# A change to a kernel

A Trainium2 kernel in Tile. Each change is traced through the code before it is run; then its result is given, and at the end why.

## The inputs

From the reference program:

~~~python
D_MODEL = 1024
BATCH = 1
SEQ = 256
DEPTH = 1
N_MIXERS = 2
EPS = 1e-6
ATT_Q_HEADS = 16
ATT_KV_HEADS = 4
ATT_GROUP = ATT_Q_HEADS // ATT_KV_HEADS
ATT_HEAD_DIM = 64
WINDOW = 128
ATT_BLOCK = 128
REL_BUCKETS = 32
REL_MAX_DIST = 128
RET_HEADS = 4
RET_QK_DIM = D_MODEL // RET_HEADS
RET_V_DIM = 2 * RET_QK_DIM
RET_CHUNK = 128
ROPE_BASE = 10000.0
FFN_HIDDEN = -(-8 * D_MODEL // (3 * 256)) * 256
DEPTH_2 = 2
GRID_W = 64
CTX_LEN = 256
LN_EPS = 1e-5
HEAD_DIM = 64
N_HEADS_A = D_MODEL // (2 * HEAD_DIM)
V_DIM = 2 * HEAD_DIM
QK_W = N_HEADS_A * 2 * HEAD_DIM
V_W = N_HEADS_A * V_DIM
ATTN_OUT = V_W
ATTN_SCALE = HEAD_DIM ** -0.5
Q_BLOCK = 128
ROPE_AXIS_PAIRS = HEAD_DIM // 4
CHUNK = 128
SGU_GROUPS = 4
SGU_W = D_MODEL // 2
SGU_GC = SGU_W // SGU_GROUPS
AB_IN = 2 * QK_W + V_W + 2 * SGU_W
AB_OUT = ATTN_OUT + SGU_W
AB_SPLITS = [QK_W, 2 * QK_W, 2 * QK_W + V_W, 2 * QK_W + V_W + SGU_W]
POOL_WINDOWS = (2, 4, 8, 16)
N_POOL_GROUPS = len(POOL_WINDOWS)
P_HEADS = 8
def setup_inputs(seed=0):
    out = dict(first_inputs(seed))
    for name, value in second_inputs(seed + 1).items():
        if name != "x":
            out[name + "_2"] = value
    return out
def setup_inputs(seed=0):
    import zlib
    import numpy as np
    out = dict(_drawn_inputs(seed))
    spreads = {}
    factors = {'att_sink': 64.0,
     'mix_norm_pre': 3.535,
     'mix_norm_post': 2.702,
     'ffn_norm_post': 3.246,
     'ada_b_2': 2.995,
     'diff_lam_2': 5.476,
     'diff_norm_g_2': 23.652,
     'sgu_ln_g_2': 22.225,
     'sgu_ln_b_2': 45.488,
     'sgu_b_2': 7.431,
     'pool_scale_2': 4.878}
    for name, (base, spread) in spreads.items():
        noise = np.random.default_rng([zlib.crc32(name.encode()), seed]).standard_normal(out[name].shape)
        drawn = base * np.exp(spread * noise) if base else spread * noise
        out[name] = __import__('jax').numpy.asarray(drawn.astype(out[name].dtype))
    for name, factor in factors.items():
        out[name] = (out[name] * factor).astype(out[name].dtype)
    return out
~~~

## The kernel

This version passes the check below. Parts that the changes do not touch are left out, as marked.

~~~python
import math
from contextlib import ExitStack
import numpy as np
import concourse.bass as bass
import concourse.tile as tile
from concourse import mybir
from concourse._compat import with_exitstack
F32 = mybir.dt.float32
F32R = mybir.dt.float32r
F16 = mybir.dt.float16
I32 = mybir.dt.int32
U32 = mybir.dt.uint32
AF = mybir.ActivationFunctionType
OP = mybir.AluOpType
AX = mybir.AxisListType.X
P = 128
D = 1024
KD = 8
NTOK = 256
FFT = 22
EPS = 1e-6
LN_EPS = 1e-5
ALPHA = 4.0 ** 0.25
LAM_INIT = 0.8 - 0.6 * math.exp(-0.3 * 0)
NEG = -3.0e38
GSC = 16384.0
PAIRS = [(a, 16 // (a + 1)) for a in range(16)]
NCAND = sum(n for _, n in PAIRS)
C_MPRE, C_MPOST, C_FPRE, C_FPOST = 0, 8, 16, 24
C_AB1, C_AB2 = 32, 80
C_LNG, C_LNB = 176, 208
C_DNG, C_SGUB, C_PSC = 240, 241, 245
NCOLS = 253
K_ID, K_REV, K_COS, K_SIN, K_CAND = 0, 128, 256, 384, 512
NK = 512 + 64
LOOK = 2
class _Weights:
    def __init__(self, plan, load, split):
        self.plan, self.load, self.split = plan, load, split
        self.raw, self.parts = {}, {}
        self.loaded = self.done = self.used = 0
    def load_to(self, n):
        while self.loaded < min(n, len(self.plan)):
            self.raw[self.loaded] = self.load(self.plan[self.loaded][1])
            self.loaded += 1
    def split_to(self, n):
        while self.done < min(n, len(self.plan)):
            self.load_to(self.done + 1)
            r = self.raw.pop(self.done)
            self.parts[self.done] = self.split(r, self.plan[self.done][2])
            self.done += 1
            self.load_to(self.done + LOOK)
    def ahead(self, n):
        self.split_to(self.used + n)
    def use(self, key, look=LOOK):
        assert self.plan[self.used][0] == key, (self.plan[self.used][0], key)
        self.split_to(self.used + 1 + look)
        w = self.parts.pop(self.used)
        self.used += 1
        return w
def _plan(t):
    p = [(("q", j), t["att_q"][j], None) for j in range(8)]
    p += [(("o", k), t["att_o"][k], None) for k in range(8)]
    for j in range(FFT):
        p += [(("fi", j, z), t["ffn_in"][z * FFT + j], None) for z in range(2)]
    p += [(("fo", k), t["ffn_out"][k], None) for k in range(FFT)]
    for g in AB_ORDER:
        p += [(("ab", g, k), t["ab_in"][g, k], None) for k in range(4)]
    p += [(("abo", k), t["ab_out"][k], BIG[AB_OUT_ORDER.index(k) % 2] if k in AB_OUT_ORDER[-TAIL:] else None) for k in AB_OUT_ORDER]
    for li in range(2):
        if li == 1:
            p += [(("pi", k), t["pool_in"][k], "pool" if k == 0 else None) for k in range(8)]
            p += [(("pg", k), t["pool_grp"][k], "big") for k in range(2)]
            p += [(("po", k), t["pool_out"][k], BIG[k % 2] if k >= 8 - TAIL else None) for k in range(8)]
        p += [(("wq", li, g), t["wq"][li, g], "pool" if g in Q_POOL else None) for g in range(16)]
        def u(a, b):
            return [(("u", li, e), t["u"][li, e], "pool" if e in U_POOL or e in U_POOL0 else None) for e in range(a, b)]
        def v(a, b, offload=()):
            return [(("v", li, e), t["v"][li, e], "pool" if e in offload else BIG[e % 2] if e >= P - TAIL else None) for e in range(a, b)]
        p += u(0, 112) + v(0, 16) + u(112, 128) + v(16, 64, V_POOL) + v(64, 128)
    return p
TAIL = 4
NEXT = 3
BIG = ("big", "big")
AB_ORDER = (2, 0, 6, 7, 3, 4, 1, 5)
AB_OUT_ORDER = (8, 9, 10, 11, 0, 1, 2, 3, 4, 5, 6, 7)
Q_POOL = (0, 9, 12, 15)
U_POOL0 = (2, 5, 8, 11, 14)
U_POOL = tuple(range(65, 112, 6))
V_POOL = tuple(range(16, 62, 2))
@with_exitstack
def tile_two_blocks(ctx: ExitStack, tc: tile.TileContext, t: dict, taps=None):
    nc = tc.nc
    ctx.enter_context(nc.allow_non_contiguous_dma(reason="bias table and small rows"))
    taps = taps or {}
    const = ctx.enter_context(tc.tile_pool(name="const", bufs=1))
    p_t4 = ctx.enter_context(tc.tile_pool(name="t4", bufs=4))
    p_raw = ctx.enter_context(tc.tile_pool(name="raw", bufs=5))
    p_hi = ctx.enter_context(tc.tile_pool(name="hi", bufs=3))
    p_lo = ctx.enter_context(tc.tile_pool(name="lo", bufs=3))
    p_h = ctx.enter_context(tc.tile_pool(name="hT", bufs=1))
    p_big = ctx.enter_context(tc.tile_pool(name="big", bufs=7))
    p_s1 = ctx.enter_context(tc.tile_pool(name="s1", bufs=5))
    p_sm = ctx.enter_context(tc.tile_pool(name="sm", bufs=16))
    p_c8 = ctx.enter_context(tc.tile_pool(name="c8", bufs=6))
    p_pk = ctx.enter_context(tc.tile_pool(name="pk", bufs=1))
    ps_mm = ctx.enter_context(tc.tile_pool(name="mm", bufs=8, space=bass.MemoryType.PSUM))
    p_dr = ctx.enter_context(tc.tile_pool(name="dr", bufs=1, space=bass.MemoryType.DRAM))
    ctx.enter_context(tc.manual_schedule())
    adma = nc.scalar.dma_start
    vec, act, pool, pe, dma = nc.vector, nc.scalar, nc.gpsimd, nc.tensor, nc.sync.dma_start
    def tap(name, src, view=None):
        if name in taps:
            dma(out=taps[name] if view is None else view(taps[name]), in_=src)
    def tap_acc(name, acc):
        if name in taps:
            for i in range(4):
                y = s1(512)
                vec.tensor_copy(out=y, in_=acc[i])
                tap(name, y, lambda a, i=i: a[i // 2 * P:i // 2 * P + P, i % 2 * 512:i % 2 * 512 + 512])
    def mm(shape):
        n = int(np.prod(shape[1:]))
        v = ps_mm.tile([P, 512], F32, tag="mm", name="mm")[:, 0:n]
        return v.rearrange("p (a b) -> p a b", b=shape[2]) if len(shape) == 3 else v
    def t4(n=1024, dt=F32):
        b = p_t4.tile([P, 1024], F32, tag="t4", name="t4")
        return (b if dt == F32 else b.bitcast(dt))[:, 0:n]
    def s1(n=256, dt=F32):
        return p_s1.tile([P, 512], dt, tag="s1", name="s1")[:, 0:n]
    def sm(n):
        return p_sm.tile([P, 16], F32, tag="sm", name="sm")[:, 0:n]
    def c8():
        return p_c8.tile([P, 8], F32, tag="c8", name="c8")
    def big(dt=F32):
        return p_big.tile([P, 4096], dt, tag="big", name="big")
    def big_T(dt, n=16):
        b = big(dt).rearrange("p (k n) -> p k n", n=NTOK)
        return [b[:, i * n:(i + 1) * n, :] for i in range(16 // n)]
    def hT_tiles():
        return (p_h.tile([P, KD, NTOK], F32R, tag="hTh", name="hTh"),
                p_h.tile([P, KD, NTOK], F32R, tag="hTl", name="hTl"))
    def chunks_of(x):
        return [x[:, i // 2, (i % 2) * 512:(i % 2) * 512 + 512] for i in range(4)]
    def load(src):
        r = p_raw.tile([P, 1024], F32, tag="raw", name="raw")
        dma(out=r, in_=src)
        return r
    def hilo(src, hi, lo, eng=None):
        act.activation(out=hi, in_=src, func=AF.Copy)
        (eng or vec).tensor_tensor(out=lo, in0=src, in1=hi.bitcast(F32), op=OP.subtract)
    spare = []
    def split(r, eng):
        if eng and "big" in eng:
            if not spare:
                b = big(F32R).rearrange("p (z c) -> p z c", z=4)
                spare.extend([(b[:, 0], b[:, 1]), (b[:, 2], b[:, 3])])
            hi, lo = spare.pop(0)
        else:
            hi = p_hi.tile([P, 1024], F32R, tag="hi", name="hi")
            lo = p_lo.tile([P, 1024], F32R, tag="lo", name="lo")
        hilo(r, hi, lo, pool if eng and "pool" in eng else vec)
        return hi, lo
    W = _Weights(_plan(t), load, split)
    def mm3(out, parts):
        n = len(parts)
        for i, (sh, sl, mh, ml) in enumerate(parts):
            pe.matmul(out, lhsT=sh, rhs=mh, start=(i == 0), stop=False)
            pe.matmul(out, lhsT=sh, rhs=ml, start=False, stop=False)
            pe.matmul(out, lhsT=sl, rhs=mh, start=False, stop=(i == n - 1))
    def gemm_t(out, w, hT):
        wh, wl = [x.rearrange("p (k c) -> p k c", c=P) for x in w]
        mm3(out, [(wh[:, k, :], wl[:, k, :], hT[0][:, k, :], hT[1][:, k, :]) for k in range(KD)])
    def gemm_n(acc, sT, w, first, last, halves=(0, 1)):
        (sh, sl), (wh, wl) = sT, w
        cs = [slice(c * 512, c * 512 + 512) for c in range(2)]
        for hf in halves:
            o = acc[hf * 2:hf * 2 + 2]
            tk = slice(hf * P, hf * P + P)
            for c in range(2):
                pe.matmul(o[c], lhsT=sh[:, tk], rhs=wh[:, cs[c]], start=first, stop=False)
            for c in range(2):
                pe.matmul(o[c], lhsT=sh[:, tk], rhs=wl[:, cs[c]], start=False, stop=False)
            for c in range(2):
                pe.matmul(o[c], lhsT=sl[:, tk], rhs=wh[:, cs[c]], start=False, stop=last)
    def ramp(left, tail):
        if tail < TAIL:
            return LOOK if left > tail else left
        return min(left + NEXT - 1, LOOK + max(0, tail + 4 - left))
    def gemm_rows(acc, sTs, keys, first=True, pumps=0, tail=2):
        n = len(sTs)
        for k in range(n - tail):
            gemm_n(acc, sTs[k], W.use(keys[k], ramp(n - k, tail)), first and k == 0, False)
            pump(pumps)
        return [(sTs[k], W.use(keys[k], ramp(n - k, tail))) for k in range(n - tail, n)]
    def gemm_tail(acc, tail, hf):
        tk = slice(hf * P, hf * P + P)
        for c in range(2):
            cs = slice(c * 512, c * 512 + 512)
            for i, ((sh, sl), (wh, wl)) in enumerate(tail):
                o = acc[hf * 2 + c]
                pe.matmul(o, lhsT=sh[:, tk], rhs=wh[:, cs], start=False, stop=False)
                pe.matmul(o, lhsT=sh[:, tk], rhs=wl[:, cs], start=False, stop=False)
                pe.matmul(o, lhsT=sl[:, tk], rhs=wh[:, cs], start=False, stop=(i == len(tail) - 1))
    fill_q = []
    credit = [0.0]
    def fill(budget):
        credit[0] = min(credit[0] + budget, 3.0) if fill_q else 0.0
        while fill_q and credit[0] > 0:
            c, f = fill_q.pop(0)
            f()
            credit[0] -= c
    def fill_all():
        while fill_q:
            fill_q.pop(0)[1]()
    pending = []
    def pump(n):
        while n > 0 and pending:
            try:
                next(pending[0])
                n -= 1
            except StopIteration:
                pending.pop(0)
    def drain():
        pump(10 ** 6)
    mods = [const.tile([P, 48], F32, name=f"mod{i}") for i in range(4)]
# ... lines 226 to 241 left out
    def silu_row(row):
        act.activation(out=row, in_=row, func=AF.Silu)
        return row
    def row_of(col8):
        out = t4()
        for q in range(2):
            b = mm([P, 4, P])
            for i in range(4):
                pe.matmul(b[:, i, :], lhsT=col8[:, q * 4 + i:q * 4 + i + 1].to_broadcast([P, P]), rhs=ident,
                          start=True, stop=True)
            act.activation(out=out[:, q * 512:q * 512 + 512], in_=b.rearrange("p a b -> p (a b)"), func=AF.Copy)
        return out
    def row_dma(src):
        r = t4()
        dma(out=r, in_=src.partition_broadcast(P))
        return r
    def cmul(a, b):
        o = c8()
        vec.tensor_tensor(out=o, in0=a, in1=b, op=OP.mult)
        return o
    def fold(sc, sh, g=None, b=None):
        s = c8()
        if g is None:
            vec.tensor_scalar(out=s, in0=sc, scalar1=1.0, scalar2=None, op0=OP.add)
            return s, sh
        vec.scalar_tensor_tensor(out=s, in0=sc, scalar=1.0, in1=g, op0=OP.add, op1=OP.mult)
        if b is None:
            return s, sh
        o = c8()
        vec.scalar_tensor_tensor(out=o, in0=sc, scalar=1.0, in1=b, op0=OP.add, op1=OP.mult)
        vec.tensor_tensor(out=o, in0=o, in1=sh, op=OP.add)
        return s, o
    def ln_fold(li, mod):
        o = li * 16
        return fold(mod[:, 32:40], mod[:, 24:32], cols[:, C_LNG + o:C_LNG + o + 8], cols[:, C_LNB + o:C_LNB + o + 8])
    def T_banks(qs=range(4)):
        return {q: mm([P, 2, NTOK]) for q in qs}
    def T_half(bs, src, hf):
        for q, b in bs.items():
            for i in range(2):
                dc = q * 2 + i
                pe.transpose(b[:, i, hf * P:hf * P + P], src[:, hf, dc * P:dc * P + P], ident)
    def T_out(bs, sc, sh, dst, tapname=None, on_vec=(1, 3)):
        for q, b in bs.items():
            f = s1(512).rearrange("p (a b) -> p a b", b=NTOK)
            for i in range(2):
                dc = q * 2 + i
                a, o = sc[:, dc:dc + 1], sh[:, dc:dc + 1]
                if q in on_vec:
                    vec.tensor_scalar(out=f[:, i, :], in0=b[:, i, :], scalar1=a, scalar2=o, op0=OP.mult, op1=OP.add)
                else:
                    act.activation(out=f[:, i, :], in_=b[:, i, :], func=AF.Identity, scale=a, bias=o)
            if tapname:
                tap(tapname, f, lambda a, q=q: a[:, q * 2:q * 2 + 2, :])
            hilo(f, dst[0][:, q * 2:q * 2 + 2, :], dst[1][:, q * 2:q * 2 + 2, :])
    def T_part(bs, fs, q, hf, sc, sh, dst, e1, e2, e3):
        f, tk = fs[q].rearrange("p (a b) -> p a b", b=NTOK), slice(hf * P, hf * P + P)
        for i in range(2):
            a, o = sc[:, q * 2 + i:q * 2 + i + 1], sh[:, q * 2 + i:q * 2 + i + 1]
            if e1 is act:
                act.activation(out=f[:, i, tk], in_=bs[q][:, i, tk], func=AF.Identity, scale=a, bias=o)
            elif e1:
                e1.tensor_scalar(out=f[:, i, tk], in0=bs[q][:, i, tk], scalar1=a, scalar2=o, op0=OP.mult, op1=OP.add)
        hi, lo = [d[:, 2 * q:2 * q + 2, tk] for d in dst]
        if e2:
            e2.activation(out=hi, in_=f[:, :, tk], func=AF.Copy)
        if e3:
            e3.tensor_tensor(out=lo, in0=f[:, :, tk], in1=hi.bitcast(F32), op=OP.subtract)
    def rsqrt(out, var, eps, mul=1.0):
        n = out.shape[-1]
        v = sm(n)
        vec.tensor_scalar(out=v, in0=var, scalar1=mul, scalar2=eps, op0=OP.mult, op1=OP.add)
        pool.tensor_tensor(out=out, in0=v, in1=mhalf[:, 0:n], op=OP.pow)
    def rms_scale(chunks):
        ss = sm(2)
        for i in range(2):
            act.activation(out=s1(512), in_=chunks[i], func=AF.Square, scale=D ** -0.5, accum_out=ss[:, i:i + 1])
        v = sm(1)
        vec.scalar_tensor_tensor(out=v, in0=ss[:, 0:1], scalar=EPS, in1=ss[:, 1:2], op0=OP.add, op1=OP.add)
        r = sm(1)
        pool.tensor_tensor(out=r, in0=v, in1=mhalf[:, 0:1], op=OP.pow)
        return r
    def rms_mul(src, dst, hf, r):
        c, d = [chunks_of(z)[hf * 2:hf * 2 + 2] for z in (src, dst)]
        act.activation(out=d[0], in_=c[0], func=AF.Copy, scale=r)
        vec.tensor_scalar(out=d[1], in0=c[1], scalar1=r, scalar2=None, op0=OP.mult)
    def rms_half(src, dst, hf):
        rms_mul(src, dst, hf, rms_scale(chunks_of(src)[hf * 2:hf * 2 + 2]))
    def rms_rows(acc, row, hf):
        r = rms_scale(acc[hf * 2:hf * 2 + 2])
        y = [s1(512) for _ in range(2)]
        for i in range(2):
            vec.tensor_tensor(out=y[i], in0=acc[hf * 2 + i], in1=row[:, i * 512:i * 512 + 512], op=OP.mult)
        return y, r
    def rms_residual(yr, X, hf):
        y, r = yr
        for i, x in enumerate(chunks_of(X)[hf * 2:hf * 2 + 2]):
            vec.scalar_tensor_tensor(out=x, in0=y[i], scalar=r, in1=x, op0=OP.mult, op1=OP.add)
    def ln_stats(src):
        n = src.shape[-1]
        k = n // 512
        st_ = p_c8.tile([P, 2, 6], F32, tag="st", name="st")
        for i in range(k):
            vec.bn_stats(out=st_[:, i, :], in_=src[:, i * 512:i * 512 + 512])
        mv = sm(2)
        vec.bn_aggr(out=mv, in_=st_[:, 0:k, :])
        r = sm(1)
        rsqrt(r, mv[:, 1:2], LN_EPS)
        return mv[:, 0:1], r
    def ln_acc(acc, grow, X, i, stats):
        x, c = chunks_of(X)[i], i % 2
        tmp = s1(512)
        vec.tensor_tensor(out=tmp, in0=acc[i], in1=grow[:, c * 512:c * 512 + 512], op=OP.mult)
        vec.scalar_tensor_tensor(out=x, in0=x, scalar=ALPHA, in1=tmp, op0=OP.mult, op1=OP.add)
        vec.bn_stats(out=stats[:, c, :], in_=x)
    def ln_scale(stats):
        mv, r = sm(2), sm(1)
        vec.bn_aggr(out=mv, in_=stats)
        rsqrt(r, mv[:, 1:2], LN_EPS)
        return mv[:, 0:1], r
    def ln_shift(mu, r):
        nb = sm(1)
        vec.scalar_tensor_tensor(out=nb, in0=mu, scalar=-1.0, in1=r, op0=OP.mult, op1=OP.mult)
        return r, nb
    def ln_norm(X, n, i, rn, eng):
        x, o, (r, nb) = chunks_of(X)[i], chunks_of(n)[i], rn
        if eng is act:
            act.activation(out=o, in_=x, func=AF.Identity, scale=r, bias=nb)
        else:
            eng.tensor_scalar(out=o, in0=x, scalar1=r, scalar2=nb, op0=OP.mult, op1=OP.add)
    def new_stats():
        return p_c8.tile([P, 2, 6], F32, tag="st", name="st")
    def T_last(bs, fs, out):
        for q, e in ((0, (act, None, None)), (1, (vec, None, None)), (0, (None, act, vec)), (1, (None, act, None)),
                     (3, (vec, None, None)), (1, (None, None, vec)), (2, (act, act, vec)), (3, (None, act, vec))):
            T_part(bs, fs, q, 1, *out, *e)
    def T_room():
        b = big()
        return [b[:, 512 * q:512 * q + 512] for q in range(4)]
    def ln_last(acc, tail, grow, X, n, lgrow, lbrow, store):
        st_ = [new_stats() for _ in range(2)]
        xc, nn = chunks_of(X), chunks_of(n)
        def aff(i, eng, part):
            row = (lgrow, lbrow)[part][:, i % 2 * 512:i % 2 * 512 + 512]
            eng.tensor_tensor(out=xc[i], in0=(nn, xc)[part][i], in1=row, op=(OP.mult, OP.add)[part])
            if part:
                store(i, xc[i])
        gemm_tail(acc, tail, 0)
        ln_acc(acc, grow, X, 0, st_[0])
        ln_acc(acc, grow, X, 1, st_[0])
        rn = ln_shift(*ln_scale(st_[0]))
        for i in range(2):
            ln_norm(X, n, i, rn, act)
        gemm_tail(acc, tail, 1)
        ln_acc(acc, grow, X, 2, st_[1])
        aff(0, pool, 0)
        aff(0, pool, 1)
        aff(1, pool, 0)
        ln_acc(acc, grow, X, 3, st_[1])
        mu, r = ln_scale(st_[1])
        aff(1, pool, 1)
        for i in (2, 3):
            s = slice(i % 2 * 512, i % 2 * 512 + 512)
# ... lines 405 to 409 left out
    def ln_residual(acc, tail, grow, X, n, out, mid=None):
        st_ = [new_stats() for _ in range(2)]
        gemm_tail(acc, tail, 0)
        ln_acc(acc, grow, X, 0, st_[0])
        ln_acc(acc, grow, X, 1, st_[0])
# ... lines 415 to 417 left out
        ln_norm(X, n, 1, rn, act)
        bs = T_banks()
        gemm_tail(acc, tail, 1)
        T_half(bs, n, 0)
        ln_acc(acc, grow, X, 2, st_[1])
        fs = T_room()
        T_part(bs, fs, 0, 0, *out, act, act, pool)
        ln_acc(acc, grow, X, 3, st_[1])
        q1 = ln_scale(st_[1])
        T_part(bs, fs, 1, 0, *out, act, act, pool)
        T_part(bs, fs, 2, 0, *out, vec, None, None)
        rn = ln_shift(*q1)
        ln_norm(X, n, 3, rn, act)
        ln_norm(X, n, 2, rn, vec)
        T_part(bs, fs, 3, 0, *out, vec, None, None)
        T_part(bs, fs, 2, 0, *out, None, act, pool)
        T_part(bs, fs, 3, 0, *out, None, act, pool)
        if mid:
            mid(0)
        T_half(bs, n, 1)
        T_last(bs, fs, out)
        if mid:
            mid(1)
    def affine(X, n, lgrow, lbrow, engines):
        for i, (xc, nn) in enumerate(zip(chunks_of(X), chunks_of(n))):
            s = slice((i % 2) * 512, (i % 2) * 512 + 512)
            e = engines[i]
            e.tensor_tensor(out=xc, in0=nn, in1=lgrow[:, s], op=OP.mult)
            e.tensor_tensor(out=xc, in0=xc, in1=lbrow[:, s], op=OP.add)
    cols = const.tile([P, NCOLS], F32, name="cols")
    kst = const.tile([P, NK], F32, name="kst")
    xn = big().rearrange("p (z s d) -> p z s d", z=2, s=2)
    X, N = xn[:, 0], xn[:, 1]
    xspill = p_dr.tile([NTOK, D], F32, name="xspill")
    crow = t4()
    dma(out=crow, in_=t["c"].partition_broadcast(P))
    mhalf = const.tile([P, 2], F32, name="mhalf")
# ... lines 455 to 462 left out
    def kv_load(k):
        dma(out=kvw[:, k * 1024:k * 1024 + 1024], in_=t["att_kv"][k])
# ... lines 465 to 480 left out
    rb = const.tile([32, 16], F32, name="rb")
    sink = const.tile([P, 16], F32, name="sink")
    oh = t4(512)
    msk = t4(512)
    btab = p_dr.tile([16, 512], F32, name="btab")
# ... lines 486 to 491 left out
    pe.matmul(b[0:16, :], lhsT=rb, rhs=oh[0:32, :], start=True, stop=True)
    bs = T_banks()
    for hf in range(2):
        rms_half(X, N, hf)
        T_half(bs, N, hf)
        next(first)
    vec.tensor_tensor(out=msk[0:16, :], in0=b[0:16, :], in1=msk[0:16, :], op=OP.add)
    dma(out=btab, in_=msk[0:16, :])
    hT = hT_tiles()
    B2 = big()
    qT = B2[:, 0:2048].rearrange("p (j n) -> p j n", n=NTOK)
# ... lines 503 to 505 left out
    acc = [mm([P, 512]) for _ in range(2)]
    s1c = const.tile([P, 8], F32, name="s1c")
    for k2 in range(4):
# ... lines 509 to 511 left out
        vec.scalar_tensor_tensor(out=s1c[:, j:j + 2], in0=mod1[:, 8 + j:10 + j], scalar=1.0,
                                 in1=cols[:, C_MPRE + j:C_MPRE + j + 2], op0=OP.add, op1=OP.mult)
        T_out({k2: bs[k2]}, s1c, mod1[:, 0:8], hT, "h1", ())
        wh, wl = split(kvw[:, k2 * 1024:k2 * 1024 + 1024], None)
        for kk in range(2):
            k = j + kk
            w = slice(kk * 512, kk * 512 + 512)
            for hf in range(2):
                tk = slice(hf * P, hf * P + P)
                pe.matmul(acc[hf], lhsT=hT[0][:, k, tk], rhs=wh[:, w], start=(k == 0), stop=False)
                pe.matmul(acc[hf], lhsT=hT[0][:, k, tk], rhs=wl[:, w], start=False, stop=False)
                pe.matmul(acc[hf], lhsT=hT[1][:, k, tk], rhs=wh[:, w], start=False, stop=(k == 7))
    for _ in first:
        pass
# ... lines 526 to 531 left out
    def q_tile(j):
        b = mm([P, NTOK])
        gemm_t(b, W.use(("q", j), 1), hT)
        act.activation(out=qT[:, j, :], in_=b, func=AF.Copy, scale=0.125)
    for hf in range(2):
# ... lines 537 to 546 left out
    act.activation(out=vR, in_=b, func=AF.Copy)
    pending.append(ada(t["ada1"], crow, mod1, C_AB1, range(16, 40)))
    oTh, oTl = big_T(F32R, 8)
    pT_all = big()
    pT_buf = [pT_all[:, 512 * i:512 * i + 512].rearrange("p (s q) -> p s q", q=NTOK) for i in range(8)]
# ... lines 552 to 566 left out
        vec.tensor_reduce(out=m, in_=lg, axis=AX, op=OP.max)
        nm = sm(2)
        vec.tensor_scalar(out=nm, in0=m, scalar1=sk, scalar2=-1.0, op0=OP.max, op1=OP.mult)
        st["l", u] = lg, nm, sk
    def a_exp(u):
        lg, nm, sk = st.pop(("l", u))
        dn = sm(4)
        for hf in range(2):
            act.activation(out=lg[:, hf, :], in_=lg[:, hf, :], func=AF.Exp, bias=nm[:, hf:hf + 1],
                           accum_out=dn[:, hf:hf + 1])
        act.activation(out=dn[:, 2:4], in_=nm, func=AF.Exp, bias=sk)
        st["e", u] = lg, dn
    def a_norm(u):
        lg, dn = st.pop(("e", u))
        rc = sm(2)
        vec.tensor_tensor(out=rc, in0=dn[:, 0:2], in1=dn[:, 2:4], op=OP.add)
        vec.reciprocal(out=rc, in_=rc)
        vec.tensor_scalar(out=lg[:, 0, :], in0=lg[:, 0, :], scalar1=rc[:, 0:1], scalar2=None, op0=OP.mult)
        act.activation(out=lg[:, 1, :], in_=lg[:, 1, :], func=AF.Copy, scale=rc[:, 1:2])
        st["p", u] = lg
    def a_transpose(u):
        lg = st.pop(("p", u))
        b = mm([P, 2, NTOK])
        for s in range(2):
            for hf in range(2):
                pe.transpose(b[:, s, hf * P:hf * P + P], lg[:, hf, s * P:s * P + P], ident)
        pT = pT_buf[u % 8]
        act.activation(out=pT, in_=b, func=AF.Copy)
        st["t", u] = pT
    def a_values(u):
        j, par = divmod(u, 2)
        pT = st.pop(("t", u))
        if par == 0:
            st["o", j] = mm([P, NTOK])
        o = st["o", j]
        kvh = 2 * (j // 4) + par
        for s in range(2):
            pe.matmul(o[64 * par:64 * par + 64, :], lhsT=vR[:, s, kvh * 64:kvh * 64 + 64], rhs=pT[:, s, :],
                      start=(s == 0), stop=(s == 1))
    def a_out(j):
        hilo(st.pop(("o", j)), oTh[:, j, :], oTl[:, j, :])
    acc_o = []
    def o_tile(k):
        if k == 0:
            acc_o.extend(mm([P, 512]) for _ in range(4))
        gemm_n(acc_o, (oTh[:, k, :], oTl[:, k, :]), W.use(("o", k)), k == 0, False)
    for u in range(16 + 5):
        if u == 12:
            prow_c = cmul(mod1[:, 16:24], cols[:, C_MPOST:C_MPOST + 8])
        if 0 <= u - 1 < 16:
            a_norm(u - 1)
        if u < 16:
            a_scores(u)
        if u >= 5 and u % 2 == 1 and (u - 5) // 2 < 8:
            a_out((u - 5) // 2)
        if u % 2:
            W.ahead(2)
        if 0 <= u - 2 < 16:
            a_transpose(u - 2)
        if 0 <= u - 3 < 16:
            a_values(u - 3)
        if u < 16:
            a_exp(u)
        if u % 2 == 0 and u // 2 + 1 < 8:
            q_tile(u // 2 + 1)
        if u >= 16:
            o_tile(u - 16)
        pump(2 if u in (13, 17, 20) else 1)
    acc = acc_o
    prow = row_of(prow_c)
    tail = gemm_rows(acc, [(oTh[:, k, :], oTl[:, k, :]) for k in range(5, 8)], [("o", k) for k in range(5, 8)], False)
    bs = T_banks()
    gemm_tail(acc, tail, 0)
    gemm_tail(acc, tail, 1)
    yr = [rms_rows(acc, prow, 0)]
    rms_residual(yr[0], X, 0)
    drain()
    s2c, b2c = fold(mod1[:, 32:40], mod1[:, 24:32], cols[:, C_FPRE:C_FPRE + 8])
    yr.append(rms_rows(acc, prow, 1))
    r0 = rms_scale(chunks_of(X)[0:2])
    rms_residual(yr[1], X, 1)
    rms_mul(X, N, 0, r0)
    T_half(bs, N, 0)
    r1 = rms_scale(chunks_of(X)[2:4])
    W.ahead(1)
    rms_mul(X, N, 1, r1)
    T_half(bs, N, 1)
    W.ahead(2)
    tap("x1a", X, lambda a: a.rearrange("(s p) d -> p s d", p=P))
    hT = hT_tiles()
    T_out(bs, s2c, b2c, hT)
    cT = big_T(F32R, 8)
    CB = big()
    rp = [CB[:, 512 * i:512 + 512 * i] for i in range(4)]
    crow2 = CB[:, 2048:3072]
    ccrow = CB[:, 3072:4096]
    dma(out=ccrow, in_=t["c_ctx"].partition_broadcast(P))
    dma(out=crow2, in_=t["c_2"].partition_broadcast(P))
    for hf in range(2):
        dma(out=N[:, hf, :], in_=t["ctx"][hf * P:hf * P + P, :])
    mod2, mod3, modc = mods[1], mods[2], mods[3]
    pending.append(ada(t["ada2"][0], ccrow, modc, C_AB2, range(0, 16)))
    pending.append(ada(t["ada1"], crow, mod1, C_AB1, range(40, 48)))
    pending.append(ada(t["ada2"][0], crow2, mod2, C_AB2, range(0, 48)))
    uh, ul = big_T(F32R)[0], big_T(F32R)[0]
    uh2, ul2 = big_T(F32R, 8)
    uT = [(uh[:, j, :], ul[:, j, :]) if j < 16 else (uh2[:, j - 16, :], ul2[:, j - 16, :]) for j in range(FFT)]
    def ff_post(j, b):
        a = s1()
        act.activation(out=a, in_=b[:, 0, :], func=AF.Silu)
        u = s1()
        vec.tensor_tensor(out=u, in0=a, in1=b[:, 1, :], op=OP.mult)
        hilo(u, uT[j][0], uT[j][1])
    prev = None
    for j in range(FFT):
        b = mm([P, 2, NTOK])
        gemm_t(b[:, 0, :], W.use(("fi", j, 0)), hT)
        if j == 0:
            silu_row(ccrow)
            silu_row(crow2)
        if prev is not None:
            ff_post(*prev)
        pump(2 if j % 4 == 3 else 1)
        gemm_t(b[:, 1, :], W.use(("fi", j, 1)), hT)
        prev = (j, b)
        if j == 16:
            sc, sh = fold(modc[:, 8:16], modc[:, 0:8])
        if j >= 18:
            bs = T_banks([j - 18])
            for hf in range(2):
                T_half(bs, N, hf)
            T_out(bs, sc, sh, cT)
    ff_post(*prev)
    acc = [mm([P, 512]) for _ in range(4)]
    for k in range(FFT - 4):
        gemm_n(acc, uT[k], W.use(("fo", k)), k == 0, False)
        pump(1 if k % 4 else 0)
    prow = row_of(cmul(mod1[:, 40:48], cols[:, C_FPOST:C_FPOST + 8]))
    tail = gemm_rows(acc, uT[-4:], [("fo", k) for k in range(FFT - 4, FFT)], False, 1)
    sc, sh = fold(mod2[:, 8:16], mod2[:, 0:8])
    gemm_tail(acc, tail, 0)
    gemm_tail(acc, tail, 1)
    bs = T_banks()
    yr = rms_rows(acc, prow, 0)
    rms_residual(yr, X, 0)
    T_half(bs, X, 0)
    yr = rms_rows(acc, prow, 1)
    W.ahead(1)
    rms_residual(yr, X, 1)
    T_half(bs, X, 1)
    W.ahead(2)
    tap("block1", X, lambda a: a.rearrange("(s p) d -> p s d", p=P))
    hT = hT_tiles()
    T_out(bs, sc, sh, hT, "ab_hx")
    QB = big()
    qT = QB[:, 0:2048].rearrange("p (h n) -> p h n", n=NTOK)
# ... lines 723 to 726 left out
    lam = const.tile([P, 4], F32, name="lam")
    def rope(o, hf):
# ... lines 729 to 735 left out
        vec.tensor_tensor(out=tb[:, 0], in0=bb, in1=sn, op=OP.mult)
        vec.tensor_tensor(out=tb[:, 1], in0=a, in1=sn, op=OP.mult)
        vec.tensor_tensor(out=r3[:, :, 0, :], in0=a, in1=cs, op=OP.mult)
        vec.tensor_tensor(out=r3[:, :, 1, :], in0=bb, in1=cs, op=OP.mult)
        pool.tensor_tensor(out=r3[:, :, 0, :], in0=r3[:, :, 0, :], in1=tb[:, 0], op=OP.subtract)
        pool.tensor_tensor(out=r3[:, :, 1, :], in0=r3[:, :, 1, :], in1=tb[:, 1], op=OP.add)
        return r
    def nat_T(r, dst):
        b = mm([P, 4, P])
        for i in range(4):
            pe.transpose(b[:, i, :], r[:, i * P:i * P + P], ident)
        act.activation(out=dst, in_=b, func=AF.Copy)
    todo = []
    def do_next():
        if todo:
            todo.pop(0)()
    def ab_evac(gidx, o4):
        q4 = gidx % 2 * 4
        q5 = gidx % 2 * 512
        if gidx < 4:
            dst, off = (qT, 0) if gidx < 2 else (kT, 256)
            rs = {}
            def rot(hf):
                rs[hf] = rope(o4[hf], hf)
            def ctx_copy(hf):
                rs[2 + hf] = t4(512)
                act.activation(out=rs[2 + hf], in_=o4[2 + hf], func=AF.Copy)
            todo.append(lambda: rot(0))
            todo.append(lambda: rot(1))
            todo.append(lambda: nat_T(rs[0], dst[:, q4:q4 + 4, off:off + P]))
            todo.append(lambda: nat_T(rs[1], dst[:, q4:q4 + 4, off + P:off + 2 * P]))
            if gidx >= 2:
                todo.append(lambda: [ctx_copy(hf) for hf in range(2)])
                todo.append(lambda: [nat_T(rs[2 + hf], dst[:, q4:q4 + 4, hf * P:hf * P + P]) for hf in range(2)])
        elif gidx < 6:
            todo.insert(0, lambda: [act.activation(out=vA[:, (i + 2) % 4, q5:q5 + 512], in_=o4[i], func=AF.Copy)
                                 for i in range(4)])
        else:
            todo.append(lambda: [act.activation(out=(gu if gidx == 6 else gv)[:, hf, :], in_=o4[hf],
                                                func=AF.Gelu_apprx_tanh) for hf in range(2)])
    def ab_group(gidx, pumps=0):
# ... lines 777 to 779 left out
        o4 = [mm([P, 512]) for _ in range(4 if kvg else 2)]
        srcs = [(hT, 0, o4[0]), (hT, 1, o4[1])]
        if kvg:
            srcs = [(cT, 0, o4[2]), (cT, 1, o4[3])] + srcs
        def tile_mm(k2, w, srcs):
            wh, wl = w
            for (s, hf, o) in srcs:
                tk = slice(hf * P, hf * P + P)
                for kk in range(2):
                    k = k2 * 2 + kk
                    c = slice(kk * 512, kk * 512 + 512)
                    pe.matmul(o, lhsT=s[0][:, k, tk], rhs=wh[:, c], start=(k == 0), stop=False)
                    pe.matmul(o, lhsT=s[0][:, k, tk], rhs=wl[:, c], start=False, stop=False)
                    pe.matmul(o, lhsT=s[1][:, k, tk], rhs=wh[:, c], start=False, stop=(k == 7))
        for k2 in range(4):
            tile_mm(k2, W.use(("ab", gidx, k2)), srcs)
# ... lines 796 to 799 left out
    def lam_prep():
        lamv = t4(256)
        dma(out=lamv, in_=t["diff_lam"].partition_broadcast(P))
        for i in range(2):
            vec.scalar_tensor_tensor(out=s1(64), in0=lamv[:, i * 128:i * 128 + 64], scalar=1.0,
                                     in1=lamv[:, i * 128 + 64:i * 128 + 128], op0=OP.mult, op1=OP.mult,
                                     accum_out=lam[:, i:i + 1])
        act.activation(out=lam[:, 0:2], in_=lam[:, 0:2], func=AF.Exp)
        vec.tensor_tensor(out=lam[:, 2:3], in0=lam[:, 0:1], in1=lam[:, 1:2], op=OP.subtract)
        vec.tensor_scalar(out=lam[:, 3:4], in0=lam[:, 2:3], scalar1=LAM_INIT, scalar2=-1.0, op0=OP.add, op1=OP.mult)
    iota4 = const.tile([P, P, 4], F16, name="iota4")
    dng = const.tile([P, 1], F32, name="dng")
    vec.tensor_scalar(out=dng, in0=cols[:, C_DNG:C_DNG + 1], scalar1=1.0 - LAM_INIT, scalar2=None, op0=OP.mult)
# ... lines 813 to 847 left out
    while len(pending) > 1:
        pump(1)
    pending.append(ada(t["ada2"][1], crow2, mod3, C_AB2 + 48, range(0, 8)))
    for gidx, pumps in zip(AB_ORDER, (1, .5, .5, .5, 2, 2, .5, 2)):
        ab_group(gidx, pumps)
        if gidx == 7:
            gate = gate_steps()
            todo.extend([lambda: next(gate, None)] * 7)
    lam_prep()
    while todo:
        do_next()
    drain()
    def d_scores(u):
# ... lines 861 to 864 left out
        for m in range(2):
            b = mm([P, 512])
            pr = slice(64 * m, 64 * m + 64)
            pe.matmul(b, lhsT=qT[pr, h, hf * P:hf * P + P], rhs=kT[pr, h, :], start=True, stop=True)
            bk.append(b)
        mx = sm(2)
        for m in range(2):
            vec.tensor_reduce(out=mx[:, m:m + 1], in_=bk[m], axis=AX, op=OP.max)
        vec.tensor_scalar(out=mx, in0=mx, scalar1=-0.125, scalar2=None, op0=OP.mult)
        st["s", u] = e, bk, mx
    def d_exp(u):
        e, bk, mx = st.pop(("s", u))
        dn = sm(2)
        for m in range(2):
            act.activation(out=e[m], in_=bk[m], func=AF.Exp, bias=mx[:, m:m + 1], scale=0.125,
                           accum_out=dn[:, m:m + 1])
        st["e", u] = e, dn
    def d_scale(u):
        e, dn = st.pop(("e", u))
        rc = sm(2)
        vec.reciprocal(out=rc, in_=dn)
        vec.tensor_tensor(out=rc[:, 1:2], in0=rc[:, 1:2], in1=lam[:, 3:4], op=OP.mult)
        act.activation(out=e[1], in_=e[1], func=AF.Copy, scale=rc[:, 1:2])
        st["m", u] = e, rc
    def d_mix(u):
        e, rc = st.pop(("m", u))
        vec.scalar_tensor_tensor(out=e[0], in0=e[0], scalar=rc[:, 0:1], in1=e[1], op0=OP.mult, op1=OP.add)
        st["p", u] = e[0]
    def d_transpose(u):
        p = st.pop(("p", u))
        b = mm([P, 4, P])
        for s in range(4):
            pe.transpose(b[:, s, :], p[:, s * P:s * P + P], ident)
        aT = rp[u % 4].rearrange("p (s q) -> p s q", q=P)
        act.activation(out=aT, in_=b, func=AF.Copy)
        st["t", u] = aT
    def d_values(u):
        h, hf = divmod(u, 2)
        aT = st.pop(("t", u))
        if hf == 0:
            st["o", h] = mm([P, 4, P])
        ob = st["o", h]
        for s in range(4):
            pe.matmul(ob[:, hf, :], lhsT=aT[:, s, :], rhs=vA[:, s, h * P:h * P + P], start=(s == 0), stop=(s == 3))
    def d_squares(h):
        ob = st["o", h]
        ss = sm(2)
        for z in range(2):
            act.activation(out=s1(P), in_=ob[:, z, :], func=AF.Square, accum_out=ss[:, z:z + 1])
        st["q", h] = ss
    def d_rms(h):
        r = sm(2)
        rsqrt(r, st.pop(("q", h)), LN_EPS, 1.0 / P)
        st["r", h] = r
    def d_on(h):
        ob, r = st["o", h], st.pop(("r", h))
        on = s1()
        for z in range(2):
            vec.tensor_scalar(out=on[:, z * P:z * P + P], in0=ob[:, z, :], scalar1=r[:, z:z + 1], scalar2=None,
                              op0=OP.mult)
        st["n", h] = on
    def d_flip(h):
        on = st.pop(("n", h))
        b = st["o", h].rearrange("p a b -> p (a b)")[:, 256:512]
        for z in range(2):
            pe.transpose(b[:, z * P:z * P + P], on[:, z * P:z * P + P], ident)
    def d_out(h):
        b = st.pop(("o", h)).rearrange("p a b -> p (a b)")[:, 256:512]
        f = s1()
        act.activation(out=f, in_=b, func=AF.Copy, scale=dng)
        hilo(f, cat[h][0], cat[h][1])
    def at(u, first, step=2, n=8):
        h, odd = divmod(u - first, step)
        return h if not odd and 0 <= h < n else None
    iota_f = t4(512)
    dma(out=iota_f, in_=t["iota"])
    acc = None
# ... lines 942 to 945 left out
    for u in range(16 + 6):
# ... lines 947 to 968 left out
        for _ in range((2, 2, 1, 1, 1, 1)[u - 16] if u >= 16 else 0):
            if acc is None:
                acc = [mm([P, 512]) for _ in range(4)]
            k = ab_out.pop(0)
            gemm_n(acc, cat[k], W.use(("abo", k), ramp(len(ab_out) + 1, TAIL)), k == 8, False)
        if 0 <= u - 3 < 16:
            d_values(u - 3)
        if at(u, 6) is not None:
            d_flip(at(u, 6))
    scsh = ln_fold(0, mod2)
    tail = gemm_rows(acc, [cat[k] for k in ab_out], [("abo", k) for k in ab_out], False, tail=TAIL)
    def peer(li, hT, mod, before_a, ada_next, after):
        A = {}
# ... lines 982 to 985 left out
        for i in range(2):
            kt_ = t4()
            dma(out=kt_, in_=t["keys"][li][:, i * 1024:i * 1024 + 1024])
            keys.append(kt_.rearrange("p (g k) -> p g k", k=P))
        top_t = t4()
        tv = top_t[:, 0:512].rearrange("p (r k) -> p r k", k=16)
        ti = top_t[:, 512:1024].bitcast(U32).rearrange("p (r k) -> p r k", k=16)
        tops = {}
        pk16 = p_pk.tile([P, 4, NTOK], F16, tag="pk16", name="pk16")
        def grp(g):
            return A[g].rearrange("p (i n) -> p i n", n=NTOK)
        def q_group(g):
            b = mm([P, NTOK])
            gemm_t(b, W.use(("wq", li, g)), hT)
            return b
        def q_evac(g, b):
            act.activation(out=qh[:, g, :], in_=b, func=AF.Copy)
        def s_group(g):
            b = mm([P, 2, P])
            for hf in range(2):
                pe.matmul(b[:, hf, :], lhsT=qh[:, g, hf * P:hf * P + P], rhs=keys[g // 8][:, g % 8, :],
                          start=True, stop=True)
            act.activation(out=sc_[:, :, g, :], in_=b, func=AF.Copy)
            fill_q.append((2.1, lambda: top16([(sc_[:, hf, g, :], tv[:, hf * 16 + g, :], ti[:, hf * 16 + g, :])
                                               for hf in range(2)])))
        def top16(rows):
            for o in (0, 8):
                for s, v, i in rows:
                    vec.max(out=v[:, o:o + 8], in_=s)
                for s, v, i in rows:
                    vec.max_index(out=i[:, o:o + 8], in_max=v[:, o:o + 8], in_values=s)
                if o == 0:
                    for s, v, i in rows:
                        vec.match_replace(out=s, in_to_replace=v[:, 0:8], in_values=s, imm_value=NEG)
# ... lines 1020 to 1025 left out
        def cands(part):
# ... lines 1027 to 1029 left out
            if part == 0:
                tops["b"] = t4()
                vec.tensor_copy(out=tif, in_=ti.rearrange("p r k -> p (r k)"))
                vec.tensor_scalar(out=ti4[:, :, 0, :], in0=ti4[:, :, 0, :], scalar1=float(P), scalar2=None, op0=OP.mult)
            dst, src, eng = ((cs, tv4, vec), (ci, ti4, pool))[part]
            off = 0
            for a in range(9):
# ... lines 1037 to 1040 left out
        def bs_bp():
            b = tops["b"]
            return (b[:, 0:256].rearrange("p (h k) -> p h k", k=16),
                    b[:, 256:512].bitcast(U32).rearrange("p (h k) -> p h k", k=16))
        def best(h):
            bs, bp = bs_bp()
            top16([(cs[:, i, :], bs[:, i, :], bp[:, i, :]) for i in (h, h + 1)])
        def eq_of(h):
            o = (h % 4) * 800
            return scr[:, o:o + 800].rearrange("p (k c) -> p k c", c=NCAND)
        def pick_eq(h):
            bs, bp = bs_bp()
            if h == 0:
                vec.tensor_copy(out=bpf, in_=bp)
            eq = eq_of(h)
            vec.tensor_tensor(out=eq, in0=bpf[:, h, :].unsqueeze(2).to_broadcast([P, 16, NCAND]),
                              in1=cand_iota.unsqueeze(1).to_broadcast([P, 16, NCAND]), op=OP.is_equal)
            pool.tensor_tensor(out=eq, in0=eq, in1=ci[:, h, :].unsqueeze(1).to_broadcast([P, 16, NCAND]), op=OP.mult)
        def pick_sum(h):
            vec.tensor_reduce(out=idx[:, h * 16:h * 16 + 16], in_=eq_of(h), axis=AX, op=OP.add)
        def gates():
            bs, bp = bs_bp()
            vec.tensor_tensor(out=gt, in0=bs, in1=bs[:, :, 0:1].to_broadcast([P, 16, 16]), op=OP.subtract)
            act.activation(out=gt, in_=gt, func=AF.Exp)
# ... lines 1065 to 1077 left out
        def picks_T():
            for q, src in enumerate([i12[:, 0:256], i12[:, 256:512], gt.rearrange("p h k -> p (h k)")]):
                b = mm([P, NTOK])
                for hf in range(2):
                    pe.transpose(b[:, hf * P:hf * P + P], src[:, hf * P:hf * P + P], ident)
                act.activation(out=pk16[:, q, :], in_=b, func=AF.Copy)
                if q == 2:
                    vec.tensor_tensor(out=pk16[:, 3, :], in0=b, in1=pk16[:, 2, :], op=OP.subtract)
        def queue_topk():
            fill_q.append((2.0, lambda: cands(0)))
            fill_q.append((0.5, lambda: cands(1)))
            for h in range(0, 16, 2):
                fill_q.append((1.4, lambda h=h: best(h)))
            fill_q.append((0.3, gates))
            for h in range(18):
                fill_q.append((1.8, lambda h=h: [h < 16 and pick_eq(h), h >= 2 and pick_sum(h - 2)]))
            fill_q.append((2.5, decode))
            fill_q.append((0.5, picks_T))
        held = {}
        def g_hot(c, n0):
            sl = slice(n0, n0 + 8)
            def v(q):
                return pk16[:, q, sl].rearrange("p (a n) -> p a n", n=4).unsqueeze(2)
# ... lines 1101 to 1112 left out
        def g_mm(c, n0):
            o2, oh_, ol_ = held.pop(("hot", n0))
            b = mm([P, 8, 64])
            for n in range(8):
                a, m = divmod(n, 4)
                pe.matmul(b[:, n, :], lhsT=o2[:, a, :, m], rhs=oh_[:, a, :, m], start=True, stop=False)
                pe.matmul(b[:, n, :], lhsT=o2[:, a, :, m], rhs=ol_[:, a, :, m], start=False, stop=True)
            held["g", n0] = b
        def g_mult(c, n0):
            b = held.pop(("g", n0))
            for gg in range(4):
                ag = grp(c * 4 + gg)[:, :, n0:n0 + 8]
                vec.scalar_tensor_tensor(out=ag, in0=b[:, :, gg * 16:gg * 16 + 16].rearrange("p n i -> p i n"),
                                         scalar=1.0 / GSC, in1=ag, op0=OP.mult, op1=OP.mult)
        def queue_g(c):
            def step(i):
                if i >= 1 and i <= 32:
                    g_mm(c, (i - 1) * 8)
                if i < 32:
                    g_hot(c, i * 8)
                if i >= 2:
                    g_mult(c, (i - 2) * 8)
            for i in range(34):
                fill_q.append((1.9, lambda i=i: step(i)))
        a_post = []
        def a_tile(e):
            w = W.use(("u", li, e))
            if e % 2 == 0:
                held["a"] = mm([P, 2, NTOK])
            gemm_t(held["a"][:, e % 2, :], w, hT)
            while a_post:
                a_post.pop(0)()
            if e % 2 == 1:
                g, o, b = e // 16, (e % 16) - 1, held.pop("a")
                if g not in A:
                    A[g] = big()
                a_post.append(lambda: act.activation(out=grp(g)[:, o:o + 2, :], in_=b, func=AF.Gelu_apprx_tanh))
        def a_flush():
            while a_post:
                a_post.pop(0)()
        def w_pair(e2, room=None):
            w = grp(e2 // 8)[:, (e2 % 8) * 2:(e2 % 8) * 2 + 2, :]
            if room is None:
                wh, wl = [s1(512, F32R).rearrange("p (a n) -> p a n", n=NTOK) for _ in range(2)]
            else:
                wh, wl = room[:, 0], room[:, 1]
            hilo(w, wh, wl)
            held["w", e2] = wh, wl
# ... lines 1161 to 1179 left out
        held_next, tail = [], []
# ... lines 1181 to 1205 left out
        acc = [mm([P, 512]) for _ in range(4)]
# ... lines 1207 to 1232 left out
    def layer_tail(li, acc, tail, grow, scsh, mod, xn, after, ada_next=None):
        X, n = xn[:, 0], xn[:, 1]
        rows = [row_dma(t[z][2 * li:2 * li + 1, :]) for z in ("ln_g", "ln_b")]
        hT = hT_tiles()
        ln_residual(acc, tail, grow, X, n, (*scsh, hT))
        W.ahead(3)
        def before_a():
            affine(X, n, *rows, [pool] * 4)
            dma(out=xspill.rearrange("(s p) d -> p s d", p=P), in_=X)
        acc, xn, grow, tail, out = peer(li, hT, mod, before_a, ada_next, after)
        X, n = xn[:, 0], xn[:, 1]
# ... lines 1244 to 1248 left out
    def crow_next():
        row = row_dma(t["c_2"])
        silu_row(row)
        yield from ada(t["ada2"][1], row, mod3, C_AB2 + 48, range(8, 48))
    hT = {}
    zacc, held = [], []
    def pool_in(hf):
        if hf == 0:
            held.extend(W.use(("pi", k), 1 - k) for k in range(2))
            zacc.extend(mm([P, 512]) for _ in range(4))
        for k in range(2):
            gemm_n(zacc, (hT[0][:, k, :], hT[1][:, k, :]), held[k], k == 0, False, (hf,))
    def to_pool():
        o, o2 = C_LNG + 8, C_LNB + 8
        sc, sh = fold(mod3[:, 8:16], mod3[:, 0:8], cols[:, o:o + 8], cols[:, o2:o2 + 8])
        hT.update(enumerate(hT_tiles()))
        return (sc, sh, hT.values()), pool_in
    xn, rows = layer_tail(0, acc, tail, grow, scsh, mod2, xn, to_pool, crow_next)
    X, N = xn[:, 0], xn[:, 1]
    W.ahead(2)
    PB = big()
# ... lines 1270 to 1275 left out
    acc = zacc
    tail = gemm_rows(acc, [(hT[0][:, k, :], hT[1][:, k, :]) for k in range(2, 8)], [("pi", k) for k in range(2, 8)],
                     False)
# ... lines 1279 to 1282 left out
    vec.tensor_copy(out=zc[1], in_=acc[1])
    mb = [mm([P, 2, NTOK]) for _ in range(4)]
    act.activation(out=zc[2], in_=acc[2], func=AF.Copy)
    vec.tensor_copy(out=zc[3], in_=acc[3])
# ... lines 1287 to 1297 left out
    def pg_scale(g, b):
        f = s1(512).rearrange("p (a n) -> p a n", n=NTOK)
        for et in range(2):
            sc = cols[:, C_PSC + g * 2 + et:C_PSC + g * 2 + et + 1]
            if g % 2:
                vec.tensor_scalar(out=f[:, et, :], in0=b[:, et, :], scalar1=sc, scalar2=None, op0=OP.mult)
            else:
                act.activation(out=f[:, et, :], in_=b[:, et, :], func=AF.Copy, scale=sc)
        return g, f
# ... lines 1307 to 1319 left out
    acc = [mm([P, 512]) for _ in range(4)]
    tail = gemm_rows(acc, [(gTh[:, k, :], gTl[:, k, :]) for k in range(8)], [("po", k) for k in range(8)], tail=TAIL)
    def store(i, x):
        dma(out=t["out"][i // 2 * P:i // 2 * P + P, i % 2 * 512:i % 2 * 512 + 512], in_=x)
    layer_tail(1, acc, tail, grow, scsh, mod3, xn, lambda: store)
def _t5_bucket(rel):
    n = np.abs(rel)
    nf = np.maximum(n, 1).astype(np.float32)
    large = 8 + (np.log(nf / np.float32(8)) / np.float32(math.log(128 / 8)) * np.float32(8)).astype(np.int32)
    large = np.minimum(large, 15)
    return np.where(rel > 0, 16, 0) + np.where(n < 8, n, large)
def _shape_constants():
# ... lines 1332 to 1336 left out
    col = np.tile(np.arange(64, dtype=f), 4)
# ... lines 1338 to 1355 left out
    iota = np.tile(np.repeat(np.arange(P), 4).astype(f), (P, 1))
    return {"iota": iota, "kst": kst, "relhot": relhot, "band": band}
def _layout(i):
    def tT(w, n):
        return w.reshape(KD, P, n, P).transpose(2, 1, 0, 3).reshape(n, P, 1024)
    def colv(v):
        return v.reshape(-1, P).T
# ... lines 1363 to 1395 left out
def kernel(**inputs):
# ... lines 1397 to 1401 left out
    for name, a in arrays.items():
        t[name] = nc.dram_tensor(f"in_{name}_dram", a.shape, mybir.dt.from_np(a.dtype), kind="ExternalInput").ap()
    t["out"] = nc.dram_tensor("out_0_dram", (NTOK, D), F32, kind="ExternalOutput").ap()
# ... lines 1405 to 1409 left out
~~~

## The check

Each version is built for the chip and then run in the instruction-level simulator with its race detector on. The run must end, and the outputs must be finite and agree with the reference within bounds. A version can fail by a data race, a semaphore race, a deadlock, NaN or inf, wrong values, a read of memory that it has not written, or a refusal by the build. The simulator fills memory that was never written with NaN and refuses most reads of bytes that still belong to an earlier tile. Tile gives a tile its slot at its first write; tiles of one tag take their slots in the order in which the code first writes them, while other ready work may be reordered; a deadlock over slots is found when the kernel is built.

## Change 1, to the kernel above

~~~diff
--- before.py
+++ after.py
@@ -60,9 +60,9 @@
         return w
 def _plan(t):
     p = [(("q", j), t["att_q"][j], None) for j in range(8)]
-    p += [(("o", k), t["att_o"][k], None) for k in range(8)]
+    p += [(("o", k), t["att_o"][k], BIG[k % 2] if k >= 8 - O_TAIL else None) for k in range(8)]
     for j in range(FFT):
-        p += [(("fi", j, z), t["ffn_in"][z * FFT + j], None) for z in range(2)]
+        p += [(("fi", j, z), t["ffn_in"][z * FFT + j], "pool" if j + z == 0 else None) for z in range(2)]
     p += [(("fo", k), t["ffn_out"][k], None) for k in range(FFT)]
     for g in AB_ORDER:
         p += [(("ab", g, k), t["ab_in"][g, k], None) for k in range(4)]
@@ -81,6 +81,7 @@
     return p
 TAIL = 4
 NEXT = 3
+O_TAIL = 4
 BIG = ("big", "big")
 AB_ORDER = (2, 0, 6, 7, 3, 4, 1, 5)
 AB_OUT_ORDER = (8, 9, 10, 11, 0, 1, 2, 3, 4, 5, 6, 7)
@@ -629,32 +630,36 @@
             a_exp(u)
         if u % 2 == 0 and u // 2 + 1 < 8:
             q_tile(u // 2 + 1)
-        if u >= 16:
+        if 16 <= u < 20:
             o_tile(u - 16)
         pump(2 if u in (13, 17, 20) else 1)
     acc = acc_o
     prow = row_of(prow_c)
-    tail = gemm_rows(acc, [(oTh[:, k, :], oTl[:, k, :]) for k in range(5, 8)], [("o", k) for k in range(5, 8)], False)
-    bs = T_banks()
-    gemm_tail(acc, tail, 0)
-    gemm_tail(acc, tail, 1)
-    yr = [rms_rows(acc, prow, 0)]
-    rms_residual(yr[0], X, 0)
+    tail = gemm_rows(acc, [(oTh[:, k, :], oTl[:, k, :]) for k in range(4, 8)], [("o", k) for k in range(4, 8)], False, tail=O_TAIL)
     drain()
     s2c, b2c = fold(mod1[:, 32:40], mod1[:, 24:32], cols[:, C_FPRE:C_FPRE + 8])
-    yr.append(rms_rows(acc, prow, 1))
-    r0 = rms_scale(chunks_of(X)[0:2])
-    rms_residual(yr[1], X, 1)
-    rms_mul(X, N, 0, r0)
+    gemm_tail(acc, tail, 0)
+    y0 = rms_rows(acc, prow, 0)
+    rms_residual(y0, X, 0)
+    rms_half(X, N, 0)
+    bs = T_banks()
+    gemm_tail(acc, tail, 1)
     T_half(bs, N, 0)
+    y1 = rms_rows(acc, prow, 1)
+    hT = hT_tiles()
+    out, fs = (s2c, b2c, hT), T_room()
+    T_part(bs, fs, 0, 0, *out, act, act, pool)
+    rms_residual(y1, X, 1)
+    T_part(bs, fs, 2, 0, *out, vec, None, None)
     r1 = rms_scale(chunks_of(X)[2:4])
-    W.ahead(1)
+    T_part(bs, fs, 1, 0, *out, act, act, pool)
+    T_part(bs, fs, 3, 0, *out, vec, None, None)
     rms_mul(X, N, 1, r1)
+    T_part(bs, fs, 2, 0, *out, None, act, pool)
+    T_part(bs, fs, 3, 0, *out, None, act, pool)
     T_half(bs, N, 1)
+    T_last(bs, fs, out)
     W.ahead(2)
-    tap("x1a", X, lambda a: a.rearrange("(s p) d -> p s d", p=P))
-    hT = hT_tiles()
-    T_out(bs, s2c, b2c, hT)
     cT = big_T(F32R, 8)
     CB = big()
     rp = [CB[:, 512 * i:512 + 512 * i] for i in range(4)]
~~~

### Trace

**Step 1. The diff, hunk by hunk.**
- `_plan`: `("o", k)` for k = 4..7 gets the engine string "big". `("fi", 0, 0)` gets "pool". Touched: tags `big`, `hi`, `lo`, and the `spare` list.
- `O_TAIL = 4` is a new module constant.
- The attention loop calls `o_tile` for u = 16..19 only, which is k = 0..3.
- `gemm_rows` runs on k = 4..7 with `tail=O_TAIL`.
- `drain()` and `fold` move ahead of `gemm_tail`. `T_banks` moves to after `rms_half(X, N, 0)`.
- `T_out` is replaced by `T_part` and `T_last` with `T_room()`: one more `big` tile. `hT_tiles()` comes earlier.
- `W.ahead(1)` and the `x1a` tap are removed.

**Step 2. Key order of the weights.**
The q keys fill plan indices 0..7, so o0 is index 8 and fi(0,0) is index 16. `o_tile` uses 8..11 at u = 16..19. `gemm_rows` then asks for ("o",4)..("o",7), indices 12..15, and the assertion in `use` holds. The first `W.use` in the FFN asks for index 16. Every k from 0 to 7 is contracted exactly once.

**Step 3. Look-ahead and the hi/lo slots (3 each).**
At u = 18, `W.use(("o",2))` has used = 10 and splits to 13, so o4 is split and opens a big tile. At u = 19 the split goes to 14 (o5, second pair).

In `gemm_rows`, n = 4 and tail = 4, so the first loop has no trips. `ramp(4, 4)` is min(6, 2 + 4) = 6, so `split_to(12 + 1 + 6 = 19)` splits o6, o7, fi00, fi01 and fi10. The next ramps are 5, 4 and 3, with targets 13+6, 14+5 and 15+4, all 19.

Could a fourth hi tile be wanted? Only fi00, fi01 and fi10 sit in hi/lo, and the o3 tile was read by `o_tile(3)` earlier in the code. That is exactly three slots. The last `W.ahead(2)` asks for 18 and does nothing. In the FFN, `use(("fi",0,0))` targets 19, and `use(("fi",0,1))` targets 20, whose slot was fi00's; the matmuls of fi00 are already issued. No cycle.

**Step 4. Does `drain()` need a hi slot while those three are held?**
The body of `ada` is left out. The printed calls give it a weight array, a row and a mod tile; nothing printed puts it on hi or lo. Its raw share can be compared: at the drain `loaded` is `done + 2` (19 and 21), so two of five raw tiles are held. The old code had 17 and 19, also two. This point rests partly on unseen lines, and nothing visible points to a fault.

**Step 5. `spare` and the big slots (7).**
Four "big" splits consume two tiles of two pairs each, so `spare` is empty afterwards and later users start afresh. Each view is [P,1024] from `z=4` of 4096, matching `r`.

At u = 18, o4 is split after `a_values(15)`; scores, norm and transpose of unit 15 are issued too. Even if attention scratch fills the pool, its readers precede this write, and waiting ends. The second tile follows the loop. `T_room`'s tile is first written after both `gemm_tail` calls, so `oTh`/`oTl` and both weight tiles have all their reads before it.

`CB`, `uh`, `ul`, `uh2` and `cT` follow `T_last`; with `xn` that makes six live. The three new tiles are dead by then. No allocation waits on a later reader.

**Step 6. PSUM banks (8).**
`acc` holds 4 and `row_of` used its two before. `bs` is first written in `T_half(bs, N, 0)`, while `acc[2:4]` is still unread: at most 4 + 4 = 8. No `mm` comes between that and `T_last`; `drain()` has emptied `pending` already. The next tile is the FFN's `b`, after the readers of `acc` and `bs`. It fits.

**Step 7. Accumulation.**
o0 starts each bank with `first` = True. `gemm_tail` uses start=False throughout and stop on its last item. Each accumulator has a bank of its own, so `row_of`'s start flags elsewhere do not clear its bits. The sum is that of k = 0..7.

**Step 8. Half-by-half transposes in one bank.**
`T_half(bs, N, 1)` writes columns 128..255 and 384..511 of banks whose other columns hold half 0. Are all half-0 reads issued before? The e1 parts run for q = 0, 2, 1, 3, all ahead of `T_half(bs, N, 1)`. The Trainium skill's PSUM page says two engines on one bank and quadrant collide even at different columns, and that a start clears bits, not data. Same-bank accesses by two engines within a tensor are serialised by the framework, so `T_last`'s reads follow the second half's transposes and no collision remains.

**Step 9. Completeness of hT.**
Half 0: q0 and q1 are full; q2 and q3 get e1 on vec, then hi on act and lo on pool. Half 1 in `T_last`: q0 act, then act/vec; q1 vec, act, vec; q2 act, act, vec; q3 vec, then act, vec. Each (q, half) gets f, then hi, then lo. `fs[q]` is 512 wide, read only over the `tk` just written. All 8 k planes and 256 tokens are written before `gemm_t`.

**Step 10. Engines.**
Pool takes e3 only, with `f` and `hi` in SBUF, and the fi00 subtraction likewise. PSUM reads are on act or vec. Each Pool instruction works on the same partitions in and out, so no core needs another's data.

**Step 11. Values and small pools.**
`fold` reads `mod1[:, 24:40]` after `drain()`, which finishes range 16..40. `prow` is read in both `rms_rows`. X half 0 is updated before `rms_half`, half 1 before `r1`. The s1 pool (5) holds y0's two until the residual, then the scratch of `rms_scale`, then y1's two, read soon after. `s2c` in c8 (6) has few rivals. The old `hT` (bufs=1) had its q readers by u = 12 and its printed projection readers before the loop.

**Step 12. Forecast.**
The riskiest new accesses are the three look-ahead hi/lo splits held across `drain()`, closed by the ramp count of exactly three and by o3's earlier reads. Next comes the partial reuse of the `bs` banks, closed by the order of the e1 parts before `T_half(bs, N, 1)`. No fault was found; the remaining doubt is in the unseen `ada`. The version should pass.

Verdict before the run: it passes the check (chance of passing: 90 in 100).

### Result

The version passed the check.

## Why change 1 passed

A near version deadlocked:

~~~text
DeadlockException: Deadlock detected!
Tile big_3542 (needed by I-4400, InstActivation from kernel.py::776) is waiting for a slot of tag 'big' (without tag= or offset=, a tile's tag is its name) of pool 'big' (bufs=7); all of that tag's slots are held by big_101, big_1229, big_1391, big_1392, big_3540, big_3541, big_3547.
Tile raw_4442 (needed by I-4443, InstDMACopy from kernel.py::147) is waiting for a slot of tag 'raw' (without tag= or offset=, a tile's tag is its name) of pool 'raw' (bufs=5); all of that tag's slots are held by raw_4316, raw_4368, raw_4397, raw_4410, raw_4428.
[cut]
~~~

From that version to this one:

~~~diff
--- before.py
+++ after.py
@@ -82,5 +82,5 @@
 TAIL = 4
 NEXT = 3
-O_TAIL = 3
+O_TAIL = 4
 BIG = ("big", "big")
 AB_ORDER = (2, 0, 6, 7, 3, 4, 1, 5)
@@ -631,10 +631,10 @@
         if u % 2 == 0 and u // 2 + 1 < 8:
             q_tile(u // 2 + 1)
-        if u >= 16:
+        if 16 <= u < 20:
             o_tile(u - 16)
         pump(2 if u in (13, 17, 20) else 1)
     acc = acc_o
     prow = row_of(prow_c)
-    tail = gemm_rows(acc, [(oTh[:, k, :], oTl[:, k, :]) for k in range(5, 8)], [("o", k) for k in range(5, 8)], False, tail=O_TAIL)
+    tail = gemm_rows(acc, [(oTh[:, k, :], oTl[:, k, :]) for k in range(4, 8)], [("o", k) for k in range(4, 8)], False, tail=O_TAIL)
     drain()
     s2c, b2c = fold(mod1[:, 32:40], mod1[:, 24:32], cols[:, C_FPRE:C_FPRE + 8])
~~~

The place that could most easily have broken is the shared `spare` list. A "big" split with an empty list opens one `big` tile and cuts it into two hi/lo pairs. A pair left in `spare` belongs to a tile whose last use is still to come.

With `O_TAIL = 4`, the test `k >= 8 - O_TAIL` marks o4 to o7. Four pairs fill two tiles, `spare` ends empty, and both tiles are free after the `gemm_tail` calls. The FFN and the AB stage then find their slots.

The near version had `O_TAIL = 3`. Its o5, o6 and o7 took three pairs, so half of the second tile stayed in `spare`. The next plan entries marked "big" are the last four `abo` weights, behind the whole FFN and the `ab` groups. That tile therefore kept one of the 7 slots across both. The message shows seven holders and an activation waiting for `big_3542`. The stranded tile is likely `big_1229`, whose number lies between `big_101` and the pair `big_1391`, `big_1392`; the message does not name its role. The `raw` wait likely follows, as the weight stream stops.

The deciding rule comes from the code: where `spare` starts empty and a leftover pair is kept in it for the next user, pairs taken before a long gap must be even in number, unless the slot total over the gap leaves room for the half-used tile. The slot limit comes from the message.

On a chip. No chip run of this version is shown, and a pass in the simulator leaves that open.

The trace in hindsight. The forecast was right. Step 5 decided it: four splits "consume two tiles of two pairs each, so `spare` is empty afterwards", which is exactly what the near version lacked. Step 3's targets recount correctly: 13, 14, then 19 four times, with three hi/lo tiles held.

Step 10 is false in "Pool takes e3 only": in the changed block `rms_scale` also runs `pool.tensor_tensor` with `op=OP.pow`, on SBUF operands, so the conclusion stands.

Step 4 rested on the left-out body of `ada`; the pass settles that `drain()` does not deadlock with three hi/lo tiles held. The trace named no second fault.

To carry over. When a change routes more tiles through an allocator that cuts one pool tile into shared parts, count the parts taken before the next user. A leftover part keeps its whole slot until that user, so check the slot total over the gap.
